# A change to a kernel

A Trainium2 kernel in raw Bass. Each change is traced through the code before it is run; then its result is given, and at the end why.

## The inputs

From the reference program:

~~~python
D_MODEL = 1024
BATCH = 1
SEQ = 512
DEPTH = 2
HEAD_DIM = 64
BLOCK = 128
EPS = 1e-6
NEG = -1e30
A_HEADS = 8
A_KV_HEADS = 2
IDX_HEADS = 8
IDX_DIM = 64
TOPK_MAX = 256
LRU_WIDTH = 512
LRU_BLOCKS = 8
CONV_WIDTH = 4
LRU_C = 8.0
C_HEADS = 8
Q_LORA = 256
KV_LORA = 128
QK_NOPE = 64
QK_ROPE = 32
V_DIM = 64
ROPE_THETA = 10000.0
D_HEADS = 8
D_KV_HEADS = 2
WINDOW = 128
N_BRANCH = 4
BRANCH_WIDTH = 512
N_ALIBI = A_HEADS + D_HEADS
D_FF = 2816
IN_SPLITS = (A_HEADS * HEAD_DIM, A_KV_HEADS * HEAD_DIM, A_KV_HEADS * HEAD_DIM,
             IDX_HEADS * IDX_DIM, IDX_DIM, IDX_HEADS,
             LRU_WIDTH, LRU_WIDTH,
             Q_LORA, KV_LORA + QK_ROPE,
             D_HEADS * HEAD_DIM, D_KV_HEADS * HEAD_DIM, D_KV_HEADS * HEAD_DIM,
             N_BRANCH * D_MODEL)
IN_WIDTH = sum(IN_SPLITS)
kernel_name = "hybrid_gated_dsa_rglru_mla_swa_macaron"
gather_rows = jax.vmap(lambda rows, idx: rows[idx])
~~~

The reference program's inputs, by name, type and shape:

~~~text
x: float32 [1, 512, 1024]
c: float32 [1, 1024]
w_ada: float32 [2, 1024, 9216]
b_ada: float32 [2, 9216]
norm_g: float32 [2, 6, 1024]
ffn1_w_in: float32 [2, 1024, 5632]
ffn1_w_out: float32 [2, 2816, 1024]
w_in: float32 [2, 1024, 7656]
conv_w: float32 [2, 4, 512]
conv_b: float32 [2, 512]
lru_wa: float32 [2, 8, 64, 64]
lru_ba: float32 [2, 512]
lru_wx: float32 [2, 8, 64, 64]
lru_bx: float32 [2, 512]
lru_lambda: float32 [2, 512]
mla_g_q: float32 [2, 256]
mla_g_kv: float32 [2, 128]
mla_w_uq: float32 [2, 256, 768]
mla_w_ukv: float32 [2, 128, 1024]
swa_sinks: float32 [2, 8]
w_branch: float32 [2, 4, 512, 1024]
w_out: float32 [2, 1024, 1024]
ffn2_w_in: float32 [2, 1024, 5632]
ffn2_w_out: float32 [2, 2816, 1024]
~~~

## The kernel

This version passes the check below. Parts that the changes do not touch are left out, as marked.

~~~python
from contextlib import ExitStack
import numpy as np
import concourse.bass as bass
from concourse import mybir
F32 = mybir.dt.float32
F32R = mybir.dt.float32r
ALU = mybir.AluOpType
ACT = mybir.ActivationFunctionType
AX_X = mybir.AxisListType.X
P = 128
DEPTH, D, T, FF = 2, 1024, 512, 2816
KD = D // P
TB = T // P
FT = FF // P
HEADS, HD = 8, 64
# ... lines 16 to 26 left out
RING, LEAD = 4, 3
# ... lines 28 to 36 left out
TR_LAG, PV_LAG = 3, 4
# ... lines 38 to 43 left out
PV_HEADS = 4
PARTS = 4
def mixer_schedule():
# ... lines 47 to 74 left out
    fill = list(quarters([("in", "dk", 0), ("in", "dv", 0)]))
    for n in range(HEADS * (TB - 1)):
        yield ("index", n // HEADS + 1, n % HEADS)
        if n % 3 == 2:
            yield fill.pop(0)
# ... lines 80 to 82 left out
    first = list(quarters([("in", "dq", j) for j in range(4)] + [("in", "aq", j) for j in range(4)] +
# ... lines 84 to 86 left out
    yield from attention([(0, STEPS + 2, [*first[:2], ("vtok", "D"), *first[2:]]),
# ... lines 88 to 90 left out
    fill = list(merge("A"))
    yield ("conv", 0)
    for j in range(LRU_T + 1):
        if j > 0:
            yield ("gelu", j - 1)
        yield fill.pop(0)
        if j < LRU_T:
            yield ("lru", j)
            if j < 3:
                yield ("conv", j + 1)
                yield fill.pop(0)
    yield ("sqrt",)
    for j in range(LRU_T):
        yield ("scan", j)
        yield fill.pop(0)
    yield from fill
# ... lines 107 to 117 left out
MIX_UNITS = [it for it in MIXER if it[0] in UNIT_KINDS]
U_BANK = {it: c for c, it in enumerate(it for it in MIXER if it[0] in ("in", "gate"))}
VTOK_BANK = {"D": 7, "A": U_BANK[("gate", "C", 1)] % 2}
V_BANK, _d = {}, 0
for _it in MIXER:
    if _it[0] == "branch":
        V_BANK[("proj", _it[1], 2 * _it[2])] = _d
        V_BANK[("proj", _it[1], 2 * _it[2] + 1)] = _d + 1
        _d += 2
V_USES = _d
HALF_OF = {it: i for i, it in enumerate(it for it in MIX_UNITS if it[0] == "branch" and it in PARTED)}
FFN_UNITS = 2 * FT + FT
U_FFN = (0, FFN_UNITS + len(MIX_UNITS))
U_MIX = FFN_UNITS
UNITS = 2 * FFN_UNITS + len(MIX_UNITS)
U_OF = {it: U_MIX + i for i, it in enumerate(MIX_UNITS)}
# ... lines 134 to 140 stand in the diff
def ada_chunks(l, f):
    return ADA_FFN[f] - (2 if f == 1 and l == DEPTH - 1 else 0)
def ends(l, n):
    return l == DEPTH - 1 and n == 2
class Signal:
    def __init__(self, sem, per_layer, start=0):
        self.sem, self.per_layer, self.start = sem, per_layer, start
    def at(self, l, n):
        return l * self.per_layer + (self.start + n)
def trunk_kernel(nc, stream, ada, ada0, pars, par0, cvec, ccol, consts, mixc, lruw, x_in, out):
    with ExitStack() as ctx:
        base = 16512
        marks = {}
        def at(name, shape, dt, where):
            return nc.alloc_sbuf_tensor_at(name, shape, dt, offset=base + where)
        K = 1024
        x = at("x", [P, TB, D], F32, 0)
        hH = at("h_high", [P, KD, T], F32R, 16 * K)
        hL = at("h_low", [P, KD, T], F32R, 32 * K)
        xn = at("x_norm", [P, KD, T], F32, 32 * K)
        raw = at("w_raw", [P, RING, 1024], F32, 48 * K)
# ... lines 162 to 178 left out
        c_row = at("c_row", [P, D], F32, M0 + 64 * K)
# ... lines 180 to 252 left out
        ident = tiny("ident", P)
# ... lines 254 to 279 left out
        bank = [ctx.enter_context(nc.psum_tensor(f"bank{i}", [P, T], F32)) for i in range(8)]
        def sig(name, per_layer, start=0):
            return Signal(ctx.enter_context(nc.semaphore(name)), per_layer, start)
        raw_full = [sig(f"raw_full{i}", 0) for i in range(RING)]
        hi_ready = [sig(f"hi_ready{i}", 0) for i in range(RING)]
        lo_ready = [sig(f"lo_ready{i}", 0, 1) for i in range(RING)]
        unit_done = [sig(f"unit_done{i}", 0, 1) for i in range(RING)]
# ... lines 287 to 394 left out
        def lead_of(l, u):
            l, u = (l + 1, u - UNITS) if u >= UNITS else (l, u)
            for name, u0 in (("ffn1", U_FFN[0]), ("mixer", U_MIX), ("ffn2", U_FFN[1])):
                if u0 <= u < u0 + LEAD and (l > 0 or name != "ffn1"):
                    return name, u - u0
            return None
        def weights(l, u):
            at_lead = lead_of(l, u)
            if at_lead:
                return leadH[at_lead[0]][at_lead[1]], leadL[at_lead[0]][at_lead[1]]
            slot = use_of(l, u)[0]
            return wH[:, slot], wL[:, slot]
        def split_high(eng, l, u, i=0):
            slot, n = use_of(l, u)
            eng.wait_ge(raw_full[slot].sem, raw_full[slot].at(0, 16 * (n + i + 1)))
            if lead_of(l, u) is None:
                eng.wait_ge(unit_done[slot].sem, unit_done[slot].at(0, n + i))
            eng.activation(weights(l, u)[0][:, :], raw[:, slot], ACT.Copy).then_inc(hi_ready[slot].sem, 1)
        def split_low(eng, l, u, i=0):
            slot, n = use_of(l, u)
            eng.wait_ge(hi_ready[slot].sem, hi_ready[slot].at(0, n + i + 1))
            high, low = weights(l, u)
            eng.tensor_tensor(low[:, :], raw[:, slot], high[:, :].bitcast(F32), ALU.subtract
                              ).then_inc(lo_ready[slot].sem, 1)
        def unit_ready(eng, l, u, i=0):
            slot, n = use_of(l, u)
            eng.wait_ge(lo_ready[slot].sem, lo_ready[slot].at(0, n + i + 1))
            return slot
        def wait_unit(eng, l, u, i=0):
            slot, n = use_of(l, u)
            eng.wait_ge(unit_done[slot].sem, unit_done[slot].at(0, n + i + 1))
        def product(eng, o, w, col, rows, rhs_h, rhs_l, first, last):
            a, b = w[0][rows, col:col + P], w[1][rows, col:col + P]
            eng.matmul(o, a, rhs_h, start=first, stop=False)
            eng.matmul(o, a, rhs_l, start=False, stop=False)
            return eng.matmul(o, b, rhs_h, start=False, stop=last)
        def token_product(eng, o, w, kt, lhs_h, lhs_l, first, last):
            a, b = w[0][:, kt * T:(kt + 1) * T], w[1][:, kt * T:(kt + 1) * T]
            eng.matmul(o, lhs_h, a, start=first, stop=False)
# ... lines 434 to 437 left out
        def h_at(n):
            return 2 * KD * (n + 1) + (CN if n >= 1 else 0)
        H_C = 2 * KD * 2
        def wait_y(eng, l, n, tb, u_last):
            if tb < TB - 1:
                eng.wait_ge(y_done.sem, y_done.at(l, (TB - 1) * n + tb + 1))
            else:
                wait_unit(eng, l, u_last)
        block = ctx.enter_context(nc.Block())
        @block.sync
        def _(sp):
            sp.dma_start(c_row[:, :], cvec.partition_broadcast(P)).then_inc(consts_in.sem, 16)
            sp.dma_start(parv[:, 0:3 * KD], par0).then_inc(consts_in.sem, 16)
            sp.dma_start(skt[:, 0:KD], ccol).then_inc(consts_in.sem, 16)
            sp.dma_start(ident[:, :], consts[:, 0:P]).then_inc(consts_in.sem, 16)
            for tb in range(TB):
# ... lines 454 to 463 stand in the diff
                slot, n = use_of(l, u)
                if l * UNITS + u >= DEPTH * UNITS:
                    return
                sp.wait_ge(lo_ready[slot].sem, lo_ready[slot].at(0, n + i))
                src = stream[bass.ds(l * UNITS + u + RING * i, 1)]
                sp.dma_start(raw[:, slot], src.rearrange("a p n -> p (a n)")).then_inc(raw_full[slot].sem, 16)
            def load_ada(s, src, l, n):
                sp.wait_ge(ada_used.sem, ada_used.at(l, n + s - 1))
                sp.dma_start(ada_raw[:, s % 2], src.rearrange("a b p n -> p (a b n)")).then_inc(
                    ada_full[s % 2].sem, 16)
            sp.wait_ge(silu_ready.sem, 1)
            sp.dma_start(silu_dram, silu_start[0:1, :]).then_inc(silu_saved.sem, 16)
            sp.wait_ge(silu_saved.sem, 16)
            def save_gain(l, n):
                sp.wait_ge(gain_vec.sem, gain_vec.at(l, n + 1))
                sp.dma_start(gain_dram.rearrange("a (k p) -> p (a k)", p=P), vecC[:, :],
                             allow_slow_non_contiguous=True).then_inc(gain_saved.sem, 16)
            def load_gain(l, n):
                sp.wait_ge(gain_saved.sem, gain_saved.at(l, 16 * (n + 1)))
                sp.dma_start(gain[:, :], gain_dram.partition_broadcast(P)).then_inc(gain_ready.sem, 16)
            def swap_queries(l, u):
                sp.wait_ge(q_raw_ready.sem, q_raw_ready.at(l, u + 1))
                half = ROPE // 2
                for i in range(8):
                    sp.dma_start(q_swap[half * i:half * i + half, :], q_raw[half * (i ^ 1):half * (i ^ 1) + half, :]
                                 ).then_inc(q_swapped.sem, 16)
            def load_silu(l, f):
                sp.wait_ge(ada_free.sem, ada_free.at(l, f + 1))
                sp.dma_start(silu_c[:, :], silu_dram.partition_broadcast(P)).then_inc(silu_in.sem, 16)
# ... lines 493 to 500 left out
            for l in range(DEPTH):
                for f in range(2):
                    opened = LEAD if l == 0 and f == 0 else 0
# ... lines 504 to 508 left out
                    with sp.Fori(1 if opened else 0, ada_chunks(l, f)) as i:
                        load_chunk(l, f, i)
                    with sp.Fori(2 * ada_chunks(l, f), FT // 2) as i:
                        for j in range(4):
                            load_unit(l, U_FFN[f] + j + RING, i)
                    for v in range(FT):
# ... lines 515 to 517 left out
                        if v == LEAD + 1:
                            save_gain(l, 2 * f)
                        if v == LEAD + 3:
                            load_gain(l, 2 * f)
                    if f == 0:
                        wait_unit(sp, l, U_FFN[0] + FFN_UNITS - 1)
                        sp.dma_start(mixcs[:, :], mixc).then_inc(mixc_in.sem, 16)
                        for it in MIX_UNITS:
                            load_unit(l, U_OF[it] + RING)
                            if U_OF[it] == U_OF[("in", "misc", 0)] + LEAD:
                                sp.wait_ge(u_evicted.sem, u_evicted.at(l, U_BANK[("in", "misc", 0)] + 1))
                                sp.dma_start(k_swap[64:80, :], misc[80:96, :]).then_inc(k_swapped.sem, 16)
                                sp.dma_start(k_swap[80:96, :], misc[64:80, :]).then_inc(k_swapped.sem, 16)
                            for u in range(2):
                                if U_OF[it] == U_OF[("uq", u)] + LEAD:
                                    swap_queries(l, u)
                            if U_OF[it] == U_OF[("gate", "B", 0)] + LEAD + 1:
                                save_gain(l, 1)
                            if U_OF[it] == U_OF[("gate", "B", 0)] + LEAD + 3:
                                load_gain(l, 1)
                            if it == ("in", "rg", 0):
                                sp.wait_ge(pv_done.sem, pv_done.at(l, NS // PV_HEADS))
                                sp.dma_start(lru_w[:, :, :], lruw[bass.ds(l, 1)].rearrange("a p t n -> p (a t) n")
                                             ).then_inc(lru_in.sem, 16)
            for i in range(2 * TB):
                tb, half = i // 2, slice(T * (i % 2), T * (i % 2) + T)
                sp.wait_ge(x_ready.sem, x_ready.at(DEPTH - 1, 2 * TB * 2 + i + 1))
                sp.dma_start(out[:, tb, half], x[:, tb, half]).then_inc(stored.sem, 16)
            sp.wait_ge(stored.sem, 16 * 2 * TB)
# ... lines 547 to 561 left out
        for heads in (transposed_at(at_st) for at_st in range(NS + 4)):
            for g in heads[:1]:
                br = keys(g)[0]
                free = [(pt_user.get(where, -1), i) for i, where in enumerate(PT_AT[br])]
# ... lines 566 to 596 left out
        def _(pool):
# ... lines 598 to 600 left out
            def rstd(l, n, tb):
                c = slice(tb, tb + 1)
                pool.wait_ge(msx_ready.sem, msx_ready.at(l, TB * n + tb + 1))
                pool.tensor_tensor(rsx[:, c], msx[:, c], mhalf[:, 0:1], ALU.pow).then_inc(rsx_ready.sem, 1)
            def closing(l, n):
                for tb in range(TB):
                    c = slice(tb, tb + 1)
# ... lines 608 to 619 left out
            for l in range(DEPTH):
                for f in range(2):
                    def turn(i):
                        for pp in range(2):
                            pool.wait_ge(ffn_hi.sem, ffn_hi.at(l, f * FT + 2 * i + pp + 1))
                            m = bass.ds(2 * i + pp, 1)
                            pool.tensor_tensor(fL[:, m, :], act[:, pp:pp + 1, :], fH[:, m, :].bitcast(F32),
                                               ALU.subtract).then_inc(ffn_lo.sem, 1)
                    with pool.Fori(0, FT // 2) as i:
                        turn(i)
# ... lines 630 to 637 left out
        def bank_of(it):
            return bank[{"ckv": 2, "misc": 3}.get(it[1], U_BANK[it] % 2)]
# ... lines 640 to 651 left out
        def scalar_mixer(s, l, split_high, squares_0):
            for it in MIXER:
                kind = it[0]
                opens = it in MIXER[:LEAD + 1]
                if kind in UNIT_KINDS and not opens:
                    split_high(s, l, U_OF[it] + LEAD)
                if kind == "in":
                    name, j = it[1], it[2]
                    if name == "cq":
                        evict(s, l, it, latent[:, j])
                        if j == 1:
                            split_high(s, l, U_OF[it] + LEAD)
                    elif name == "ckv":
                        evict(s, l, it, latent[:, 2])
                    elif name == "misc":
# ... lines 667 to 669 left out
                        split_high(s, l, U_OF[it] + LEAD - 1)
                        split_high(s, l, U_OF[it] + LEAD)
# ... lines 672 to 699 left out
                elif kind == "gate":
# ... lines 701 to 703 left out
                    use = V_BANK.get(("proj", n, m - 2)) if m >= 2 else None
# ... lines 705 to 752 left out
                elif kind == "att":
                    st = it[1]
                    blk = y_block(st)
                    if blk is not None:
                        s.wait_ge(pv_done.sem, pv_done.at(l, HEADS * (blk + 1) // PV_HEADS))
                        cols = slice(blk % TB * P, (blk % TB + 1) * P)
# ... lines 759 to 817 left out
        def _(s):
# ... lines 819 to 859 left out
            def high(l, n, pair, j):
                mine = scaled_on_vector(pair, j)
                so_far = [scaled_on_vector(p, i) for p in range(2) for i in range(KD)][:KD * pair + j + 1].count(mine)
# ... lines 863 to 869 left out
                s.activation(hH[:, j, 2 * P * pair:2 * P * (pair + 1)], src, ACT.Copy).then_inc(hh_ready.sem, 1)
# ... lines 871 to 877 left out
            def opening(l, n, u_first):
# ... lines 879 to 897 left out
                split_high(s, l, u_first + LEAD)
# ... lines 899 to 903 left out
            s.activation(silu_start[:, :], c_row[:, :], ACT.Tanh, scale=0.5).then_inc(c_tanh.sem, 1)
# ... lines 905 to 907 left out
                    s.drain()
                s.activation(junk[:, :, :].rearrange("p a n -> p (a n)"), x[:, tb], ACT.Square,
                             accum_out=sx[:, tb:tb + 1]).then_inc(start_sq.sem, 1)
            s.wait_ge(start_rs.sem, 1)
            for tb in range(2):
                s.activation(x_start[:, tb], x[:, tb], ACT.Copy, scale=rsx[:, tb:tb + 1]).then_inc(start_xn[0].sem, 1)
            split_high(s, 0, 0)
            for j in range(KD):
                s.wait_ge(start_tr.sem, j + 1)
                s.wait_ge(start_vec.sem, j + 1)
                if j >= 2:
                    s.wait_ge(start_h.sem, j - 1)
                s.activation(tu[:, j % 2], bank[4 + j % 4][:, :], ACT.Identity, scale=vecA[:, j:j + 1],
                             bias=mod[:, 7 * KD + j:7 * KD + j + 1]).then_inc(start_hu.sem, 1)
                s.wait_ge(start_hu.sem, j + 1)
                s.activation(hH[:, j], tu[:, j % 2], ACT.Copy).then_inc(start_hh.sem, 1)
# ... lines 924 to 930 stand in the diff
                for f in range(2):
                    u0 = U_FFN[f]
                    def turn(i, first=False):
                        for pp in range(2):
# ... lines 935 to 945 stand in the diff
                    turn(0, True)
                    with s.Fori(1, FT // 2) as i:
                        turn(i)
                    if f == 0:
                        s.wait_ge(sp_in.sem, sp_in.at(l, 1))
                        s.activation(lt[1][:, :], lt[0][:, :], ACT.Exp, scale=-1.0).then_inc(sp_exp.sem, 1)
                    n = 2 * f
                    for q in range(FT - LEAD if ends(l, n) else FT):
                        split_high(s, l, u0 + 2 * FT + q + LEAD)
                        if q == FT // 2:
                            squares_0(l, n, u0 + 2 * FT + FT // 2 - 1)
                    closing(l, n, u0 + FFN_UNITS - 1)
                    if f == 0:
                        opening(l, 0, U_MIX)
                        scalar_mixer(s, l, split_high, squares_0)
                        closing(l, 1, U_OF[("out", KD - 1)])
# ... lines 962 to 994 left out
        def vector_mixer(v, l, diagonal, normalise, gain_build, gains_0):
            kept = None
            for it in MIXER:
                kind = it[0]
                if kind in UNIT_KINDS and kept is not None:
                    split_low(v, l, kept)
                    kept = None
                if it in PARTED:
                    kept = U_OF[it] + LEAD
                elif kind in UNIT_KINDS and it != MIXER[0]:
                    split_low(v, l, U_OF[it] + LEAD)
# ... lines 1006 to 1076 left out
                elif kind == "att":
                    vector_attention(v, l, it[1])
                    if kept is not None:
                        split_low(v, l, kept)
# ... lines 1081 to 1157 left out
        def vector_attention(v, l, st):
# ... lines 1159 to 1161 left out
            for g in ahead:
# ... lines 1163 to 1185 left out
                first = nsink[:, h:h + 1] if br == "D" else 3e38
# ... lines 1187 to 1190 left out
                v.tensor_tensor_reduce(s_sb[:, g % S_SLOTS, 0:w], scores_of(g), bias, 1.0, first, ALU.add,
# ... lines 1192 to 1194 left out
        def y_low(v, l, st):
            blk = y_block(st)
            if blk is not None:
                v.wait_ge(yhi_ready.sem, yhi_ready.at(l, blk + 1))
                cols = slice(blk % TB * P, (blk % TB + 1) * P)
# ... lines 1200 to 1203 left out
        def _(v):
            def diagonal(dst, col):
                return v.tensor_tensor(dst, ident[:, None, :].broadcast_to([P, TB, P]),
# ... lines 1207 to 1249 left out
            def mean_x(l, n, tb):
                c = slice(tb, tb + 1)
# ... lines 1252 to 1256 left out
            def mean_y(l, n, tb):
                c = slice(tb, tb + 1)
# ... lines 1259 to 1263 left out
            def update_x(l, n, tb):
                c = slice(tb, tb + 1)
# ... lines 1266 to 1286 left out
            def low(l, n, pair, j):
                cols = slice(2 * P * pair, 2 * P * (pair + 1))
                v.wait_ge(hh_ready.sem, hh_ready.at(l, h_at(n) + KD * pair + j + 1))
                v.tensor_tensor(hL[:, j, cols], (hu if scaled_on_vector(pair, j) else hu_act)[:, j % 2],
                                hH[:, j, cols].bitcast(F32), ALU.subtract).then_inc(h_ready.sem, 1)
# ... lines 1292 to 1297 left out
            def opening(l, n, u_first):
# ... lines 1299 to 1324 left out
                split_low(v, l, u_first + LEAD)
# ... lines 1326 to 1344 left out
            v.wait_ge(c_tanh.sem, 2)
            v.scalar_tensor_tensor(silu_start[:, :], silu_start[:, :], 1.0, c_row[:, :], ALU.add, ALU.mult)
            v.drain()
            v.tensor_scalar(silu_start[:, :], silu_start[:, :], 0.5, None, ALU.mult).then_inc(silu_ready.sem, 1)
            v.drain()
            v.wait_ge(start_sq.sem, TB)
            v.tensor_scalar(msx, sx[:, 0:TB], 1.0 / D, EPS, ALU.mult, ALU.add).then_inc(start_ms.sem, 1)
            v.wait_ge(start_rs.sem, 1)
            for tb in range(2, TB):
                v.tensor_scalar(x_start[:, tb], x[:, tb], rsx[:, tb:tb + 1], None, ALU.mult
                                ).then_inc(start_xn[1].sem, 1)
            def start_low(j):
                v.wait_ge(start_hh.sem, j + 1)
                v.tensor_tensor(hL[:, j], tu[:, j % 2], hH[:, j].bitcast(F32), ALU.subtract).then_inc(start_h.sem, 1)
            for j in range(KD):
                v.wait_ge(ada_start_in[j].sem, 16)
# ... lines 1361 to 1366 stand in the diff
                                           parv[:, 2 * KD + j:2 * KD + j + 1], ALU.add, ALU.mult
                                           ).then_inc(start_vec.sem, 1)
                else:
                    v.tensor_tensor_reduce(ada_start[:, 2 * j + 1], ada_start[:, 2 * j + 1], silu_start[:, :], 1.0,
                                           b1[:, j:j + 1], ALU.mult, ALU.add, mod[:, 8 * KD + j:8 * KD + j + 1])
                    v.drain()
                    v.tensor_tensor(vecA[:, j:j + 1], mod[:, 8 * KD + j:8 * KD + j + 1],
                                    parv[:, 2 * KD + j:2 * KD + j + 1], ALU.mult).then_inc(start_vec.sem, 1)
                if j == 0:
                    split_low(v, 0, 0)
# ... lines 1377 to 1386 stand in the diff
            v.sem_inc(xn_ready.sem, TB)
            v.sem_inc(tr_ready.sem, KD)
            v.sem_inc(hu_ready.sem, KD + 1)
            v.sem_inc(hua_ready.sem, KD - 1)
            v.sem_inc(hh_ready.sem, 2 * KD)
            v.sem_inc(h_ready.sem, 2 * KD)
            v.wait_ge(late_in.sem, 32)
            for l in range(DEPTH):
                v.drain()
                pars_load(v, l)
                if l > 0:
                    opening(l, -1, U_FFN[0])
                v.sem_inc(ada_free.sem, 1)
                for f in range(2):
                    u0 = U_FFN[f]
                    c0 = (ADA_OUT + 1) * f
                    def add_bias(c):
                        v.drain()
                        v.tensor_tensor(mod[:, bass.ds(c * KD, KD)], mod_sum[:, :],
                                        parv[:, bass.ds(PAR["b_ada"] + c * KD, KD)], ALU.add)
                        v.drain()
                    def turn(i, half=0, c=None, first=False):
                        def steps(group):
                            if c is not None:
                                for s in ADA_ROWS[half][group]:
                                    if s == 0:
                                        v.wait_ge(silu_in.sem, silu_in.at(l, 16 * (f + 1)))
                                    full = ada_full[s % 2]
                                    v.wait_ge(full.sem, full.at(l, 16 * (4 * c + s // 2 + 1)))
                                    ada_step(s)
                        for pp in range(2):
                            m = f * FT + 2 * i + pp
# ... lines 1419 to 1424 stand in the diff
                                                   ALU.mult)
                            opens = first and pp == 0
                            if not opens:
                                split_low(v, l, u0 + 2 * pp + 1 + LEAD, i)
                                steps(2 * pp + 1)
                            v.drain()
                            wait_unit(v, l, u0 + 2 * pp + 1, i)
# ... lines 1432 to 1438 stand in the diff
                    add_bias(c0)
                    if ada_chunks(l, f) > 1:
                        with v.Fori(1, ada_chunks(l, f)) as i:
                            turn(2 * i, 0, i + c0)
                            turn(2 * i + 1, 1, i + c0)
                            add_bias(i + c0)
                    with v.Fori(2 * ada_chunks(l, f), FT // 2) as i:
                        turn(i)
                    if f == 0:
                        lru_parameters(v, l)
                    n = 2 * f
                    for q in range(FT - LEAD if ends(l, n) else FT):
                        split_low(v, l, u0 + 2 * FT + q + LEAD)
                        if q == 1:
                            gain_build(l, n)
                        if q == FT // 2:
# ... lines 1455 to 1460 left out
                    closing(l, n, u0 + FFN_UNITS - 1)
# ... lines 1462 to 1468 left out
        def out_stage(pe, l, n, u0, units, lhs_h, lhs_l, k_ready, banks_1):
            half = units // 2
            def step(q, kt, tb):
                a, j = q // half, q % half
                k = 2 * j + kt
                cols = slice(tb * P, (tb + 1) * P)
                return token_product(pe, bank[4 - 4 * a + tb][:, :], weights(l, u0 + q), kt, lhs_h[:, k, cols],
                                     lhs_l[:, k, cols], k == 0, k == units - 1)
            for q in range(units - RING):
                if q == half:
                    banks_1()
                slot = unit_ready(pe, l, u0 + q)
                for kt in range(2):
                    if q < half:
                        k_ready(2 * q + kt)
                    for tb in range(TB):
                        mm = step(q, kt, tb)
                mm.then_inc(unit_done[slot].sem, 1)
            if units == 2 * RING:
                banks_1()
            for tb in range(TB):
                if tb == TB - 1 and not ends(l, n):
                    h_block(pe, l, n, 0)
                for q in range(units - RING, units):
                    if tb == TB - 1 and q == units - RING // 2 and not ends(l, n):
                        h_block(pe, l, n, 1)
                    slot = unit_ready(pe, l, u0 + q)
                    for kt in range(2):
                        mm = step(q, kt, tb)
                    if tb == TB - 1:
                        mm.then_inc(unit_done[slot].sem, 1)
                if tb < TB - 1:
                    mm.then_inc(y_done.sem, 1)
        def h_block(pe, l, n, tb):
            pe.wait_ge(xn_ready.sem, xn_ready.at(l, TB * n + tb + 1))
            for j in range(KD):
                at = 2 * P * (j % 2) + P * (tb % 2)
                mm = pe.transpose(bank[4 + j // 2][:, at:at + P], xn[:, j, tb * P:(tb + 1) * P], ident[:, :])
                if tb % 2 and j % 2:
                    mm.then_inc(tr_ready.sem, 1)
        def opening(pe, l, n, units):
            def products(pair, k):
                cols = slice(2 * P * pair, 2 * P * (pair + 1))
                pe.wait_ge(h_ready.sem, h_ready.at(l, h_at(n) + KD * pair + k + 1))
                for j, slot in enumerate(slots):
                    mm = product(pe, bank[j][:, cols], weights(l, units[j]), k * P, slice(0, P), hH[:, k, cols],
                                 hL[:, k, cols], k == 0, k == KD - 1)
                    if pair == 1 and k == KD - 1:
                        mm.then_inc(unit_done[slot].sem, 1)
            slots = [unit_ready(pe, l, u) for u in units]
            pe.wait_ge(x_ready.sem, x_ready.at(l, 2 * (TB * n + 2) + 1))
            for k in range(KD - 2):
                products(0, k)
            pe.wait_ge(hu_ready.sem, hu_ready.at(l, (KD + 1) * (n + 1) + KD // 2 + 1))
            pe.wait_ge(hua_ready.sem, hua_ready.at(l, (KD - 1) * (n + 1) + KD // 2 - 1))
            h_block(pe, l, n, 2)
            h_block(pe, l, n, 3)
            for k in range(KD - 2, KD):
                products(0, k)
# ... lines 1528 to 1536 stand in the diff
                    pe.wait_ge(start_vec.sem, j)
                for k in range(KD):
                    mm = pe.matmul(bank[3][:, j:j + 1], ada_start[:, 2 * j + 1, k * P:(k + 1) * P], recip[:, k:k + 1],
                                   start=k == 0, stop=k == KD - 1)
                mm.then_inc(start_scale.sem, 1)
            def x_tile(j):
                if j >= 4:
                    pe.wait_ge(start_hu.sem, j - 3)
                for tb in range(TB):
                    mm = pe.transpose(bank[4 + j % 4][:, tb * P:(tb + 1) * P], x_start[:, tb, j * P:(j + 1) * P],
                                      ident[:, :])
                mm.then_inc(start_tr.sem, 1)
            fill(8)
            pe.wait_ge(silu_col_ready.sem, 1)
            scale_row(0)
            pe.wait_ge(start_xn[0].sem, 2)
            pe.wait_ge(start_xn[1].sem, 2)
            for j in range(4):
                x_tile(j)
            fill(3)
            slots = None
            for k in range(KD):
                if k + 1 < PE_ROWS:
                    scale_row(k + 1)
                if 4 <= k + 3 < KD:
                    x_tile(k + 3)
                pe.wait_ge(start_h.sem, k + 1)
                if k == 0:
                    slots = [unit_ready(pe, 0, u) for u in range(LEAD)]
                for j, slot in enumerate(slots):
# ... lines 1567 to 1574 stand in the diff
                if it[0] == "part":
                    part, it = it[2], it[1]
                    steps = range(part * KD // PARTS, (part + 1) * KD // PARTS)
                else:
                    steps = range((PARTS - 1) * KD // PARTS if it in PARTED else 0, KD)
                first, last = steps[0] == 0, steps[-1] == KD - 1
                kind = it[0]
                if kind in ("in", "gate"):
                    slot = use_of(l, U_OF[it])[0]
                    c = U_BANK[it]
                    if first:
                        unit_ready(pe, l, U_OF[it])
                        if it[1] != "misc":
                            pe.wait_ge(u_evicted.sem, u_evicted.at(l, c - 1))
                        ahead = proj_ahead(it)
                        if ahead is not None:
# ... lines 1591 to 1593 left out
                    for k in steps:
                        mm = product(pe, bank_of(it)[:, :], weights(l, U_OF[it]), k * P, slice(0, P), hH[:, k], hL[:, k], k == 0,
                                     k == KD - 1)
                    if last:
                        mm.then_inc(unit_done[slot].sem, 1)
                elif kind == "cstats":
                    for j in range(CN):
                        col = 8 if j == 2 else 0
                        pe.wait_ge(sq_ready.sem, sq_ready.at(l, j + 1))
                        for tb in range(TB):
                            mm = pe.matmul(bank[7][:, col + tb:col + tb + 1], latent_sq[j][:, tb * P:(tb + 1) * P],
                                           ones[:, 0:1], start=j == 0 and tb == 0, stop=True, skip_group_check=True)
                        mm.then_inc(sq_used.sem, 1)
                elif kind == "cbcast":
                    pe.wait_ge(diag2_ready.sem, diag2_ready.at(l, 1))
                    for i in range(2):
                        mm = pe.matmul(bank[5 + i][:, :], ones[:, :], diag2[:, i].rearrange("p t n -> p (t n)"),
                                       start=True, stop=True)
                    mm.then_inc(bc_ready.sem, 1)
                elif kind == "uq":
                    slot = unit_ready(pe, l, U_OF[it])
                    if it[1] == 0:
                        pe.wait_ge(h_ready.sem, h_ready.at(l, H_C + CN))
                    for i in range(3):
                        if it[1] == 1 and i < 2:
                            pe.wait_ge(qn_evicted.sem, qn_evicted.at(l, i + 1))
                        for k in range(2):
                            mm = product(pe, bank[4 + i if i < 2 else 6 + it[1]][:, :], weights(l, U_OF[it]), (2 * i + k) * P, slice(0, P), yH[0][:, k],
                                         yL[0][:, k], k == 0, k == 1)
                        mm.then_inc(uq_done.sem if i < 2 else unit_done[slot].sem, 1)
                elif kind == "ukv":
                    slot = unit_ready(pe, l, U_OF[it])
                    for t in range(8):
# ... lines 1627 to 1633 left out
                        if t < HEADS // 2:
                            mm = product(pe, o[:, :], weights(l, U_OF[it]), P * t, slice(0, P), yH[0][:, 2], yL[0][:, 2],
                                         True, True)
                        else:
                            tb = slice((t - HEADS // 2) * P, (t - HEADS // 2 + 1) * P)
# ... lines 1639 to 1641 left out
                            mm = pe.matmul(o[:, :], yH[0][:, 2, tb], vl, start=False, stop=True)
                        mm.then_inc(kv_done.sem if t < 7 else unit_done[slot].sem, 1)
                elif kind == "wi":
                    pe.wait_ge(u_evicted.sem, u_evicted.at(l, U_BANK[("in", "misc", 0)] + 1))
                    for tb in range(TB):
                        mm = pe.transpose(bank[3][:, tb * P:(tb + 1) * P], misc[:, tb * P:(tb + 1) * P], ident[:, :])
                    mm.then_inc(wi_psum.sem, 1)
                elif kind == "index":
# ... lines 1650 to 1659 left out
                    for i in range(2 if n % 2 == 0 else 0):
                        rows = slice(64 * i, 64 * i + 64)
                        pe.matmul(bank[4 + (n + i) % 4][:, 0:P * (b + 1)], iq[rows, h // 2, b * P:(b + 1) * P],
                                  (misc, ik)[i][rows, 0:P * (b + 1)], start=True, stop=True).then_inc(dots_ready.sem, 1)
                elif kind == "vtok":
# ... lines 1665 to 1668 left out
                    for tb in range(TB):
                        mm = pe.transpose(bank[VTOK_BANK[br]][:, tb * P:(tb + 1) * P], src[:, tb * P:(tb + 1) * P], ident[:, :])
                    mm.then_inc(vt_psum.sem, 1)
# ... lines 1672 to 1675 left out
                elif kind == "branch":
                    n, mp = it[1], it[2]
                    slot = use_of(l, U_OF[it])[0]
                    if first:
                        unit_ready(pe, l, U_OF[it])
                    i = Y_OF[n]
                    if mp == 0 and first:
# ... lines 1683 to 1686 left out
                    for step in steps:
# ... lines 1688 to 1694 left out
                        mm = product(pe, proj_bank(n, 2 * mp + m)[:, :], weights(l, U_OF[it]), step * P, slice(0, P), yH[i][:, k], yL[i][:, k],
                                     k == 0, k == 3)
                        if step == 3 and it in HALF_OF:
                            mm.then_inc(proj_half.sem, 1)
                    if last:
                        mm.then_inc(unit_done[slot].sem, 1)
# ... lines 1701 to 1721 left out
        def tensor_attention(pe, l, st):
            if st < NS:
# ... lines 1724 to 1733 left out
                q = slice(b * P, (b + 1) * P)
                kk = slice(k0 * P, (k0 + nk) * P)
                if br == "C" and g % 4 == 0:
                    if g > 0:
                        pe.wait_ge(shifted.sem, shifted.at(l, g))
                    for i in range(4):
                        rows = slice(64 * (i % 2), 64 * (i % 2) + 64)
                        pe.matmul(scores_of(g + i), qN[rows, (h + i) // 2, q], kN[rows, (h + i) // 2, kk],
                                  start=True, stop=False)
                    for i in range(4):
                        rows = slice(32 * i, 32 * i + 32)
                        pe.matmul(scores_of(g + i), qR[rows, h // 4, q], kR[rows, kk], start=False,
                                  stop=True).then_inc(scores_ready.sem, 1)
                elif br != "C" and g % 4 == 0:
                    pe.wait_ge(shifted.sem, shifted.at(l, scores_freed(g)))
                    qq, kx = (aq, ak) if br == "A" else (dq, dk)
                    for i in range(4):
                        rows = slice(64 * (i % 2), 64 * (i % 2) + 64)
# ... lines 1752 to 1755 left out
            for e, g in enumerate(heads):
# ... lines 1757 to 1760 left out
                for i in range(nk):
                    mm = pe.transpose(bank[6][:, (e * nk + i) * P:(e * nk + i + 1) * P],
                                      s_sb[:, g % S_SLOTS, i * P:(i + 1) * P], ident[:, :])
                mm.then_inc(pt_ready.sem, 1)
        def tensor_values(pe, l, st):
            first = st - PV_LAG - (PV_HEADS - 1)
            pe.wait_ge(pt_evicted.sem, pt_evicted.at(l, first + PV_HEADS))
            if first % HEADS == 0 and first > 0:
                pe.wait_ge(ylo_ready.sem, ylo_ready.at(l, first // HEADS))
            if first % STEPS == 0:
                pe.wait_ge(vt_ready.sem, vt_ready.at(l, max(1, first // STEPS)))
            for g in range(first, first + PV_HEADS, 2):
                pair = g % HEADS // 2
                for i in range(keys(g)[4]):
                    for e in range(2):
# ... lines 1776 to 1779 left out
                        mm = pe.matmul(bank[7][HD * e:HD * e + HD, pair * P:(pair + 1) * P], vv,
                                       pt_sb[br][PT_PLACE[g + e]][:, at0:at0 + P], start=i == 0,
                                       stop=i == nk - 1)
            mm.then_inc(pv_done.sem, 1)
        @block.tensor
        def _(pe):
            for slot in range(RING):
                pe.sem_inc(unit_done[slot].sem, 1)
            pe.wait_ge(consts_in.sem, 16 * 4)
            first_opening(pe)
            pe.wait_ge(late_in.sem, 32)
            for l in range(DEPTH):
                for f in range(2):
                    u0 = U_FFN[f]
                    def turn(i, units=range(4)):
                        for j in units:
                            if j % 2 == 0:
                                pe.wait_ge(pair_done.sem, pair_done.at(l, f * FT + 2 * i + j // 2 - 1))
                            slot = unit_ready(pe, l, u0 + j, i)
                            for k in range(KD):
                                mm = product(pe, bank[j][:, :], weights(l, u0 + j + RING), k * P, slice(0, P), hH[:, k], hL[:, k],
                                             k == 0, k == KD - 1)
                            mm.then_inc(unit_done[slot].sem, 1)
# ... lines 1803 to 1809 stand in the diff
                        pe.wait_ge(ffn_lo.sem, ffn_lo.at(l, f * FT + k + 1))
                    def banks_1():
                        pe.wait_ge(pair_done.sem, pair_done.at(l, f * FT + FT))
                    out_stage(pe, l, 2 * f, u0 + 2 * FT, FT, fH, fL, k_ready, banks_1)
                    if f == 0:
                        tensor_mixer(pe, l)
def _units(w_ffn_in, w_ffn_out):
    gu = w_ffn_in.reshape(KD, P, 2, FT, P).transpose(3, 2, 1, 0, 4).reshape(2 * FT, P, KD * P)
    wo = w_ffn_out.reshape(FT // 2, 2, P, 2, D // 2).transpose(3, 0, 2, 1, 4).reshape(FT, P, KD * P)
    return [gu, wo]
def _tile(w, cols):
    return w[:, cols].reshape(-1, P, len(cols)).transpose(1, 0, 2).reshape(1, P, -1)
def _mixer_units(w_in, w_uq, w_ukv, w_branch, w_out):
    splits = {}
    at = 0
    for name, n in (("a_q", 512), ("a_k", 128), ("a_v", 128), ("i_q", 512), ("i_k", 64), ("i_w", 8), ("r_x", 512),
# ... lines 1826 to 1883 left out
def kernel(**inputs):
# ... lines 1885 to 1892 left out
    stream = np.concatenate(parts, axis=0)
# ... lines 1894 to 1897 left out
    scale0 = np.concatenate([scale0[:, :PE_ROWS], w_ada[0, 1, PE_ROWS:].transpose(1, 0, 2)], axis=1)
# ... lines 1899 to 1912 left out
    for i, name in enumerate(("lru_wa", "lru_wx")):
        for n in range(8):
            rows = slice(64 * (n % 2), 64 * (n % 2) + 64)
            lruw[:, rows, LRU_T * i + n // 2, rows] = a[name][:, n]
    consts, mixc = _constants()
    arrays = {
        "stream": stream, "ada": ada, "ada0": ada0, "pars": pars, "par0": par0, "cvec": a["c"],
# ... lines 1920 to 1931 left out
~~~

## The check

Each version is built for the chip and then run in the instruction-level simulator with its race detector on. The run must end, and the outputs must be finite and agree with the reference within bounds. A version can fail by a data race, a semaphore race, a deadlock, NaN or inf, wrong values, a read of memory that it has not written, or a refusal by the build. The simulator fills memory that was never written with NaN and refuses most reads of bytes that still belong to an earlier tile. The race detector takes semaphore waits and drains, with what follows from them, as order. Queue order serves between TensorE's matmuls and transposes, except in the row-tile case below; on another engine it does not order a compute instruction's write after an earlier compute instruction's read, whatever the distance. It also counts as data races, when nothing orders them, two engines on one PSUM bank and 32-partition quadrant, reads included; two matmuls from different row tiles of one tiling mode into one bank and quadrant; and two Pool instructions in which different Q7 cores both read or both write the same 16 partitions, the cores being counted from each operand's start partition. A wait on an engine's compute instruction covers its earlier compute instructions. Most reads of SBUF or PSUM bytes last written under another tensor's name are refused, padding included.

## Change 1, to the kernel above

~~~diff
--- before.py
+++ after.py
@@ -134,7 +134,8 @@
 ADA_FFN = (5, 3)
 ADA_OUT = ADA_FFN[0]
 ADA_GROUPS = KD
-PE_ROWS = 2
+PE_ROWS = 3
+FOURTH_AT = {2: [0], 3: [1], 5: [2], 6: [3]}
 ADA_ROWS = [[[], [0], [1], [2]], [[3], [4], [5, 6], [7]]]
 ADA_LOADS = [[[], [0, 1], [2], [3]], [[4], [5], [6], [7]]]
 C_IN = 32
@@ -454,10 +455,8 @@
                 sp.dma_start(x[:, tb], x_in[:, tb]).then_inc(x_loaded[tb].sem, 16)
             for g in range(KD):
                 sp.dma_start(ada_start[:, 2 * g:2 * g + 2], ada0[:, 2 * g:2 * g + 2]).then_inc(ada_start_in[g].sem, 16)
-                if g == 0:
-                    for u in range(LEAD):
-                        sp.dma_start(raw[:, u], stream[u]).then_inc(raw_full[u].sem, 16)
-            sp.dma_start(raw[:, LEAD], stream[LEAD]).then_inc(raw_full[LEAD].sem, 16)
+                for u in {0: range(LEAD), 2: [LEAD]}.get(g, ()):
+                    sp.dma_start(raw[:, u], stream[u]).then_inc(raw_full[u].sem, 16)
             sp.dma_start(ones[:, :], consts[:, P:2 * P]).then_inc(late_in.sem, 16)
             sp.dma_start(all_par[:, :, :], pars).then_inc(late_in.sem, 16)
             def load_unit(l, u, i=0):
@@ -924,7 +923,8 @@
                 if j == 0:
                     for u in range(1, LEAD):
                         split_high(s, 0, u)
-            split_high(s, 0, LEAD)
+                elif j == 2:
+                    split_high(s, 0, LEAD)
             for l in range(DEPTH):
                 if l > 0:
                     opening(l, -1, U_FFN[0])
@@ -935,11 +935,15 @@
                             m = f * FT + 2 * i + pp
                             if not first or pp:
                                 split_high(s, l, u0 + 2 * pp + LEAD, i)
+                            joined = first and pp == 0 and l == 0 and f == 0
+                            if joined:
+                                split_high(s, l, u0 + 2 * pp + 1 + LEAD, i)
                             wait_unit(s, l, u0 + 2 * pp, i)
                             s.wait_ge(pair_done.sem, pair_done.at(l, m - 1))
                             s.activation(tanh_g[:, pp], bank[2 * pp][:, :], ACT.Tanh, scale=0.5
                                          ).then_inc(gate_tanh.sem, 1)
-                            split_high(s, l, u0 + 2 * pp + 1 + LEAD, i)
+                            if not joined:
+                                split_high(s, l, u0 + 2 * pp + 1 + LEAD, i)
                             s.wait_ge(pair_done.sem, pair_done.at(l, m + 1))
                             s.activation(fH[:, bass.ds(2 * i + pp, 1), :], act[:, pp:pp + 1, :], ACT.Copy
                                          ).then_inc(ffn_hi.sem, 1)
@@ -1361,6 +1365,8 @@
                 v.tensor_tensor_reduce(ada_start[:, 2 * j], ada_start[:, 2 * j], silu_start[:, :], 1.0, parv[:, j:j + 1],
                                        ALU.mult, ALU.add, mod[:, 7 * KD + j:7 * KD + j + 1])
                 if j < PE_ROWS:
+                    if j == 2:
+                        start_low(j - 1)
                     v.drain()
                     v.wait_ge(start_scale.sem, j + 1)
                     v.scalar_tensor_tensor(vecA[:, j:j + 1], bank[3][:, j:j + 1], b1[:, j:j + 1],
@@ -1377,10 +1383,11 @@
                     start_low(0)
                     for u in range(1, LEAD):
                         split_low(v, 0, u)
-                elif j >= 2:
+                elif j >= 3:
                     start_low(j - 1)
+                if j == LEAD:
+                    split_low(v, 0, LEAD)
             start_low(KD - 1)
-            split_low(v, 0, LEAD)
             v.sem_inc(sx_ready.sem, 2 * TB)
             v.sem_inc(msx_ready.sem, TB)
             v.sem_inc(rsx_ready.sem, TB)
@@ -1419,6 +1426,9 @@
                             if not first or pp:
                                 split_low(v, l, u0 + 2 * pp + LEAD, i)
                             steps(2 * pp)
+                            joined = first and pp == 0 and l == 0 and f == 0
+                            if joined:
+                                split_low(v, l, u0 + 2 * pp + 1 + LEAD, i)
                             v.wait_ge(ffn_lo.sem, ffn_lo.at(l, m - 1))
                             v.wait_ge(gate_tanh.sem, gate_tanh.at(l, m + 1))
                             v.scalar_tensor_tensor(act[:, pp], tanh_g[:, pp], 1.0, bank[2 * pp][:, :], ALU.add,
@@ -1432,7 +1442,8 @@
                             v.tensor_tensor(act[:, pp], act[:, pp], bank[2 * pp + 1][:, :], ALU.mult
                                             ).then_inc(pair_done.sem, 1)
                             if opens:
-                                split_low(v, l, u0 + 2 * pp + 1 + LEAD, i)
+                                if not joined:
+                                    split_low(v, l, u0 + 2 * pp + 1 + LEAD, i)
                                 steps(2 * pp + 1)
                     turn(0, 0, c0, True)
                     turn(1, 1, c0)
@@ -1528,9 +1539,9 @@
             for k in range(KD):
                 products(1, k)
         def first_opening(pe):
-            def fill(count, b=0):
+            def fill(count):
                 for _ in range(count):
-                    pe.matmul(bank[b][:, :], ident[:, :], c_row[:, 0:T], start=True, stop=True)
+                    pe.matmul(bank[0][:, :], ident[:, :], c_row[:, 0:T], start=True, stop=True)
             def scale_row(j):
                 pe.wait_ge(ada_start_in[j].sem, 16)
                 if j >= 1:
@@ -1567,8 +1578,15 @@
                     mm = product(pe, bank[j][:, :], weights(0, j), k * P, slice(0, P), hH[:, k], hL[:, k], k == 0, k == KD - 1)
                     if k == KD - 1:
                         mm.then_inc(unit_done[slot].sem, 1)
-                if PE_ROWS - 1 <= k < KD - 2:
-                    fill(1, 3)
+                for k4 in FOURTH_AT.get(k, ()):
+                    if k4 == 0:
+                        unit_ready(pe, 0, LEAD)
+                    product(pe, bank[LEAD][:, :], weights(0, LEAD), k4 * P, slice(0, P), hH[:, k4], hL[:, k4], k4 == 0,
+                            False)
+            for k4 in range(KD // 2, KD):
+                mm = product(pe, bank[LEAD][:, :], weights(0, LEAD), k4 * P, slice(0, P), hH[:, k4], hL[:, k4], False,
+                             k4 == KD - 1)
+            mm.then_inc(unit_done[LEAD].sem, 1)
         def tensor_mixer(pe, l):
             opening(pe, l, 0, [U_OF[it] for it in MIXER[:LEAD]])
             for it in MIXER[LEAD:]:
@@ -1803,7 +1821,7 @@
                     pe.wait_ge(pair_done.sem, pair_done.at(l, f * FT))
                     if f or l:
                         opening(pe, l, 1 if f else -1, [u0 + j for j in range(LEAD)])
-                    turn(0, range(LEAD, 4))
+                    turn(0, range(LEAD if f or l else LEAD + 1, 4))
                     with pe.Fori(1, FT // 2) as i:
                         turn(i)
                     def k_ready(k):
~~~

### Trace

1. Hunks in order.
   - Constants: `PE_ROWS` goes 2 to 3, and `FOURTH_AT` is new.
   - Sync: `raw[:, 3]` loads after ada_start group 2 instead of after group 7.
   - Scalar opening: `split_high(s, 0, LEAD)` moves into the loop at j == 2.
   - Scalar turn: `joined` puts the split of unit 4 before the tanh of bank 0.
   - Vector opening: `start_low(1)` moves inside j == 2, `elif` starts at 3, and `split_low(v, 0, LEAD)` moves to j == 3.
   - Vector turn: `joined` puts the low split of unit 4 before the gate wait.
   - Tensor: `fill` loses its bank argument and the bank 3 fills go. Unit 3's products enter `first_opening` on bank 3, incrementing `unit_done[3]`.
   - Tensor turn: the first range becomes `range(4, 4)` at l = f = 0.

2. Host side of `PE_ROWS`. The printed `scale0[:, :PE_ROWS]` joined with `w_ada[0, 1, PE_ROWS:].transpose(1, 0, 2)` follows the constant, so chunk 2 arrives in the PE layout. `scale_row(2)` reads `ada_start[:, 5, ...]` after `ada_start_in[2] >= 16`. The vector engine no longer multiplies row 5; its j = 2 instruction writes only row 4. `mod[:, 8*KD+2]` is no longer written at startup. Its printed startup reader is the `else` branch, now taken only for j >= 3. `vecA[:, 2:3]` comes from bank 3 and `b1` instead.

3. Does the third scale row deadlock?
   - PE at k = 0 issues `scale_row(1)` (start_vec 1), then waits start_h 1.
   - PE at k = 1 issues `scale_row(2)` (start_vec 2) and `x_tile(4)` (start_hu 1), then waits start_h 2.
   - Vector at j = 0 gives start_vec 1, then `start_low(0)` gives start_h 1. At j = 1 it gives start_vec 2.
   - Vector at j = 2 runs `start_low(1)`, needing start_hh 2, which scalar j = 1 gives with start_vec 2 and start_tr 2. It then waits start_scale 3.

   PE issues `scale_row(2)` before its start_h 2 wait, needing start_vec 2 and the load behind `ada_start_in[2]`. `x_tile` is behind it, so start_scale 3 is never blocked. No cycle.

4. Low-part count. Calls to `start_low` are 0 at j = 0, 1 inside j = 2, then 2 through 6 for j = 3 to 7, and 7 after the loop. That is eight, in order. The `tu` slots stay safe: scalar j = 3 waits start_h 2, which is `start_low(1)`, before rewriting `tu[:, 1]`; scalar j = 2 waits start_h 1.

5. Unit 3's split.
   - Scalar after j = 2 waits `raw_full[3] >= 16`, from a DMA with no wait ahead of it on sync in the printed lines, and `unit_done[3] >= 1`, from the initial `pe.sem_inc`.
   - Vector at j = 3 waits `hi_ready[3] >= 1` after having given start_vec 4 and start_h 3.
   - Scalar reached that split needing start_vec 3, start_tr 3 and start_h 1.

   All of these come earlier, so neither engine waits on the other's future. The low split increments lo_ready[3] to 2.

6. Could bank 3 be shared badly? Three accesses matter: `scale_row(2)` writing column 2, vector reading columns 0 to 2, and the new products covering the whole bank.
   - `scale_row(2)` waits start_vec 2, after vector's read of column 1.
   - The first product (k = 2, k4 = 0) is issued after PE waits start_h 3, raised by `start_low(2)` at vector j = 3. That instruction follows the read of `bank[3][:, 2:3]` on the same engine, and a wait covers earlier ones.

   The clearing of written bits by k4 = 0 therefore hits a bank nobody else needs. PE's own writes there are in queue order.

7. Is accumulation complete? `FOURTH_AT` gives k = 2: 0, k = 3: 1, k = 5: 2, k = 6: 3; the tail gives 4 to 7. All eight chunks appear once. `start` is true only for k4 == 0; `stop` only for 7. The Trainium skill's PSUM page says a `first_mm` clears only its own 2 KiB bank, so interleaved groups in banks 0 to 2 and the transposes in banks 4 to 7 cannot erase the partial sum. Each k4 read of `hH`/`hL` is covered by start_h k+1 > k4.

8. Weights of unit 3. `weights(0, 3)`: `lead_of` rejects ffn1 at l = 0, so slot 3 of `wH`/`wL` is used. The removed path used unit 7, also slot 3 by the ring. `unit_ready(pe, 0, LEAD)` waits lo_ready[3] >= 2 (start 1 plus 1), which step 5 supplies independently of PE's k = 2 work. `unit_done[3]` becomes 2, exactly what `wait_unit(v, 0, 3)` and the split of unit 7 expect. `range(4, 4)` issues nothing, so no second increment. The later `late_in` wait protects nothing that unit 3 reads.

9. Do the earlier writes to `wH[:, 3]` and `wL[:, 3]` strike a live alias? The addresses of those and of `x_start` and `ada_start` are left out. Slots 0 to 2 are already written at j = 0 under the same tensors. The printed lines show no overlap, but this cannot be confirmed for slot 3.

10. The `joined` unit, 4, slot 0. Scalar waits raw_full[0] >= 32 and unit_done[0] >= 2. PE gives the second at k = 7 without needing any tanh. Sync loads unit 4 on lo_ready[0] >= 2, given at vector j = 0. Lines 504 to 508, which order sync's first loads, are left out; printed waits before them are on silu_ready and silu_saved, and `ada_free`, if waited there, is incremented by vector before its turn. The first ada step (s = 0) now sits behind `split_low(4)`, as it already did, since `steps(1)` came after it and `steps(0)` is empty.

11. Cross-wait in the turn. Vector waits hi_ready[0] >= 2 before gate_tanh 1. Scalar issues that split before its tanh, then waits pair_done 1 after. Vector then waits gate_tanh, multiplies, and gives pair_done 1. Orders agree. Vector writing `wL[:, 0]` is behind unit_done[0] through hi_ready. The sequence 4, 5, 6 per engine is unchanged, and in `Fori` trips `first` is False, so `joined` is False there.

12. Removed fills. They carried no increments. Both remaining calls, `fill(8)` and `fill(3)`, pass one argument and go to bank 0, which k = 0 later restarts. Reloading `raw[:, 3]` with unit 7 waits lo_ready[3] >= 2, after both readers.

13. Weighing: no printed wait lacks its increment, and counts agree. The riskiest access is the first unit 3 product into bank 3 against vector's read of the third scale column; `pe.wait_ge(start_h.sem, k + 1)` at k = 2 closes it. What remains is the hidden layout and sync's hidden load order. The forecast is a pass.

Verdict before the run: it passes the check (chance of passing: 87 in 100).

### Result

The version passed the check. It also gave the right result on a Trainium2 chip.

## Why change 1 passed

A near version read memory that it had not written, or went out of bounds:

~~~text
RuntimeError: Attempt to read data for sbuf tensor h_low_51 (id: 8) accessed memory that's uninitialized
~~~

From that version to this one:

~~~diff
--- before.py
+++ after.py
@@ -1366,4 +1366,6 @@
                                        ALU.mult, ALU.add, mod[:, 7 * KD + j:7 * KD + j + 1])
                 if j < PE_ROWS:
+                    if j == 2:
+                        start_low(j - 1)
                     v.drain()
                     v.wait_ge(start_scale.sem, j + 1)
@@ -1372,6 +1374,4 @@
                                            ).then_inc(start_vec.sem, 1)
                 else:
-                    if j == 2:
-                        start_low(j - 1)
                     v.tensor_tensor_reduce(ada_start[:, 2 * j + 1], ada_start[:, 2 * j + 1], silu_start[:, :], 1.0,
                                            b1[:, j:j + 1], ALU.mult, ALU.add, mod[:, 8 * KD + j:8 * KD + j + 1])
@@ -1540,7 +1540,7 @@
                 products(1, k)
         def first_opening(pe):
-            def fill(count, b=0):
+            def fill(count):
                 for _ in range(count):
-                    pe.matmul(bank[b][:, :], ident[:, :], c_row[:, 0:T], start=True, stop=True)
+                    pe.matmul(bank[0][:, :], ident[:, :], c_row[:, 0:T], start=True, stop=True)
             def scale_row(j):
                 pe.wait_ge(ada_start_in[j].sem, 16)
@@ -1579,6 +1579,4 @@
                     if k == KD - 1:
                         mm.then_inc(unit_done[slot].sem, 1)
-                if k == 1:
-                    fill(1, 3)
                 for k4 in FOURTH_AT.get(k, ()):
                     if k4 == 0:
~~~

The most fragile place is the call that makes `hL[:, 1]`. Raising `PE_ROWS` to 3 moves j = 2 from the `else` arm to the `if j < PE_ROWS` arm, and the trailing `elif` now starts at 3, so `start_low(1)` must stand in the first arm. It does: `if j == 2: start_low(j - 1)`, placed before the wait on start_scale.

The near version kept those two lines under `else`, where j is at least 3, so they were dead. `start_h` only counts, and does not name a chunk. There `start_low(2)` at j = 3 raised it to 2, which let PE past `pe.wait_ge(start_h.sem, k + 1)` at k = 1 to read `hL[:, 1]`, never written. The message names tensor `h_low`; that chunk 1 is the place follows from the code. With seven calls instead of eight, PE's wait for 8 at k = 7 could not be met either (not run).

The moved group in bank 3 is safe as well: its first product waits for start_h 3, raised by vector after its last read of bank 3's scale columns. The rule that a count must stand for the chunk read comes from the code; the refusal of unwritten bytes comes from the check and the message.

The trace in hindsight. The forecast was right. Step 4 decided it: it counts eight `start_low` calls in order, with chunk 1 inside j = 2, which is exactly what the near version lacked. Step 3 shows that this placement makes no cycle, and steps 6 to 8 close the bank 3 group and its `unit_done[3]` count. Steps 9, 10 and 13 left doubts about the hidden addresses of `wH` slot 3 and the hidden sync lines; the simulator pass settles these for the simulator, and the right result on the chip agrees. The `lo_ready[3]` value of 2 in steps 5 and 8 rests on an initial increment in left-out lines. Step 13 named the bank 3 product as riskiest, while the near version broke at step 4's place.

To carry over. When a branch bound such as `PE_ROWS` moves a loop index to another arm, recount every call nested in the arm it left. A semaphore that only counts calls lets a consumer pass on a later chunk's increment when one call is missing.
